# Accumulator bank assignment for the opening projections of the stick-breaking attention phase

A Trainium2 kernel in Tile, reviewed for correctness before it was run.

## The reference

~~~python
import math
import jax, jax.numpy as jnp
from jax import lax
import numpy as np
D_MODEL = 1024
BATCH = 1
SEQ = 512
DEPTH = 2
N_A_LAYERS = DEPTH // 2
N_B_LAYERS = DEPTH - N_A_LAYERS
SSM_EXPAND = 2
SSM_D_INNER = SSM_EXPAND * D_MODEL
SSM_HEAD_DIM = 64
SSM_HEADS = SSM_D_INNER // SSM_HEAD_DIM
SSM_GROUPS = 4
SSM_HEADS_PER_GROUP = SSM_HEADS // SSM_GROUPS
SSM_STATE = 128
SSM_CONV = 4
SSM_CHUNK = 128
SSM_CONV_DIM = SSM_D_INNER + 2 * SSM_GROUPS * SSM_STATE
SSM_IN_DIM = 2 * SSM_D_INNER + 2 * SSM_GROUPS * SSM_STATE + SSM_HEADS
SB_HEADS = 16
SB_HEAD_DIM = 64
SB_WIDTH = SB_HEADS * SB_HEAD_DIM
SB_BLOCK = 128
D_FF = 2816
FFN_CONV = 3
PLE_DIM = 256
NORM_EPS = 1e-6
SSM_NORM_EPS = 1e-5
kernel_name = "yoco_mamba2_stickbreak_hybrid"
def rms_norm(x, gain, eps=NORM_EPS):
    xf = x.astype(jnp.float32)
    y = xf * lax.rsqrt(jnp.mean(xf * xf, axis=-1, keepdims=True) + eps)
    return (y * gain.astype(jnp.float32)).astype(x.dtype)
def causal_depthwise_conv(u, w, b):
    k = w.shape[0]
    out = lax.conv_general_dilated(
        u, w[:, None, :].astype(u.dtype), window_strides=(1,), padding=[(k - 1, 0)],
        dimension_numbers=("NWC", "WIO", "NWC"), feature_group_count=u.shape[-1])
    return out + b.astype(u.dtype)
def ssd_chunked(x, dt, a, b_mat, c_mat):
    bsz, seq = x.shape[0], x.shape[1]
    nc, L = seq // SSM_CHUNK, SSM_CHUNK
    G, R, P, N = SSM_GROUPS, SSM_HEADS_PER_GROUP, SSM_HEAD_DIM, SSM_STATE
    xr = (x * dt[..., None]).reshape(bsz, nc, L, G, R, P)
    br = b_mat.reshape(bsz, nc, L, G, N)
    cr = c_mat.reshape(bsz, nc, L, G, N)
    a_dt = (dt * a).reshape(bsz, nc, L, G, R).transpose(0, 1, 3, 4, 2)
    a_cs = jnp.cumsum(a_dt, axis=-1)
    tri = jnp.tril(jnp.ones((L, L), dtype=bool))
    decay_in = jnp.exp(jnp.where(tri, a_cs[..., :, None] - a_cs[..., None, :], -jnp.inf))
    cb = jnp.einsum("bclgn,bcsgn->bcgls", cr, br)
    y_diag = jnp.einsum("bcgls,bcgrls,bcsgrp->bclgrp", cb, decay_in, xr)
    decay_states = jnp.exp(a_cs[..., -1:] - a_cs)
    states = jnp.einsum("bclgn,bcgrl,bclgrp->bcgrpn", br, decay_states, xr)
    states = jnp.concatenate([jnp.zeros_like(states[:, :1]), states], axis=1)
    chunk_sum = jnp.pad(a_cs[..., -1].transpose(0, 2, 3, 1), ((0, 0), (0, 0), (0, 0), (1, 0)))
    chunk_cs = jnp.cumsum(chunk_sum, axis=-1)
    tri_c = jnp.tril(jnp.ones((nc + 1, nc + 1), dtype=bool))
    decay_chunk = jnp.exp(jnp.where(tri_c, chunk_cs[..., :, None] - chunk_cs[..., None, :], -jnp.inf))
    new_states = jnp.einsum("bgrzc,bcgrpn->bzgrpn", decay_chunk, states)
    prev_states = new_states[:, :-1]
    y_off = jnp.einsum("bclgn,bcgrpn,bcgrl->bclgrp", cr, prev_states, jnp.exp(a_cs))
    return (y_diag + y_off).reshape(bsz, seq, SSM_HEADS, P)
def mamba2_mixer(h, in_proj, conv_w, conv_b, dt_bias, a_log, d_skip, norm_w, out_proj):
    bsz, seq, _ = h.shape
    zxbcdt = h @ in_proj
    z = zxbcdt[..., :SSM_D_INNER]
    xbc = zxbcdt[..., SSM_D_INNER:SSM_D_INNER + SSM_CONV_DIM]
    dt_raw = zxbcdt[..., SSM_D_INNER + SSM_CONV_DIM:]
    xbc = jax.nn.silu(causal_depthwise_conv(xbc, conv_w, conv_b)).astype(jnp.float32)
    xs = xbc[..., :SSM_D_INNER].reshape(bsz, seq, SSM_HEADS, SSM_HEAD_DIM)
    bm = xbc[..., SSM_D_INNER:SSM_D_INNER + SSM_GROUPS * SSM_STATE].reshape(bsz, seq, SSM_GROUPS, SSM_STATE)
    cm = xbc[..., SSM_D_INNER + SSM_GROUPS * SSM_STATE:].reshape(bsz, seq, SSM_GROUPS, SSM_STATE)
    dt = jax.nn.softplus(dt_raw.astype(jnp.float32) + dt_bias.astype(jnp.float32))
    a = -jnp.exp(a_log.astype(jnp.float32))
    y = ssd_chunked(xs, dt, a, bm, cm) + xs * d_skip.astype(jnp.float32)[:, None]
    g = (y.reshape(bsz, seq, SSM_D_INNER) * jax.nn.silu(z.astype(jnp.float32))).reshape(bsz, seq, SSM_GROUPS, -1)
    g = g * lax.rsqrt(jnp.mean(g * g, axis=-1, keepdims=True) + SSM_NORM_EPS)
    g = g.reshape(bsz, seq, SSM_D_INNER) * norm_w.astype(jnp.float32)
    return g.astype(h.dtype) @ out_proj
def stick_breaking_attention(q, k, v):
    seq = q.shape[1]
    scale = SB_HEAD_DIM ** -0.5
    outs = []
    for blk in range(seq // SB_BLOCK):
        q0 = blk * SB_BLOCK
        q1 = q0 + SB_BLOCK
        z = jnp.einsum("bthd,bshd->bhts", q[:, q0:q1], k[:, :q1]).astype(jnp.float32) * scale
        causal = (q0 + jnp.arange(SB_BLOCK))[:, None] > jnp.arange(q1)[None, :]
        log_beta = jax.nn.log_sigmoid(z)
        log_keep = jnp.where(causal, jax.nn.log_sigmoid(-z), 0.0)
        log_rest = lax.cumsum(log_keep, axis=3, reverse=True) - log_keep
        w = jnp.where(causal, jnp.exp(log_beta + log_rest), 0.0)
        outs.append(jnp.einsum("bhts,bshd->bthd", w.astype(v.dtype), v[:, :q1]))
    return jnp.concatenate(outs, axis=1)
def conv_glu_ffn(h, w_up, conv_w, conv_b, w_down):
    u = causal_depthwise_conv(h @ w_up, conv_w, conv_b)
    gate, val = jnp.split(u, 2, axis=-1)
    return (jax.nn.silu(gate) * val) @ w_down
def per_layer_embedding(h, p_i, norm_gain, w_gate, w_proj):
    gate = jax.nn.sigmoid(rms_norm(h, norm_gain) @ w_gate)
    return gate * (p_i @ w_proj)
def setup_inputs(seed: int = 0) -> dict:
    key = jax.random.key(seed)
    ks = iter(jax.random.split(key, 32))
    def normal(shape, scale):
        return scale * jax.random.normal(next(ks), shape, jnp.float32)
    def gain(shape):
        return 1.0 + normal(shape, 0.02)
    x = normal((BATCH, SEQ, D_MODEL), 1.0)
    p = normal((DEPTH, BATCH, SEQ, PLE_DIM), 1.0)
    attn_norm = gain((DEPTH, D_MODEL))
    ffn_norm = gain((DEPTH, D_MODEL))
    ple_norm = gain((DEPTH, D_MODEL))
    ssm_in_proj = normal((N_A_LAYERS, D_MODEL, SSM_IN_DIM), D_MODEL ** -0.5)
    ssm_conv_w = normal((N_A_LAYERS, SSM_CONV, SSM_CONV_DIM), SSM_CONV ** -0.5)
    ssm_conv_b = normal((N_A_LAYERS, SSM_CONV_DIM), 0.01)
    u = jax.random.uniform(next(ks), (N_A_LAYERS, SSM_HEADS), jnp.float32)
    dt0 = jnp.exp(u * (math.log(0.1) - math.log(0.001)) + math.log(0.001))
    ssm_dt_bias = dt0 + jnp.log(-jnp.expm1(-dt0))
    ssm_a_log = jnp.log(jax.random.uniform(next(ks), (N_A_LAYERS, SSM_HEADS), jnp.float32, 1.0, 16.0))
    ssm_d = 1.0 + normal((N_A_LAYERS, SSM_HEADS), 0.1)
    ssm_norm = gain((N_A_LAYERS, SSM_D_INNER))
    ssm_out_proj = normal((N_A_LAYERS, SSM_D_INNER, D_MODEL), SSM_D_INNER ** -0.5)
    kv_norm = gain((D_MODEL,))
    w_kv = normal((D_MODEL, 2 * SB_WIDTH), D_MODEL ** -0.5)
    w_q = normal((N_B_LAYERS, D_MODEL, SB_WIDTH), D_MODEL ** -0.5)
    w_o = normal((N_B_LAYERS, SB_WIDTH, D_MODEL), SB_WIDTH ** -0.5)
    ffn_up = normal((DEPTH, D_MODEL, 2 * D_FF), D_MODEL ** -0.5)
    ffn_conv_w = normal((DEPTH, FFN_CONV, 2 * D_FF), FFN_CONV ** -0.5)
    ffn_conv_b = normal((DEPTH, 2 * D_FF), 0.01)
    ffn_down = normal((DEPTH, D_FF, D_MODEL), D_FF ** -0.5)
    ple_gate = normal((DEPTH, D_MODEL, D_MODEL), D_MODEL ** -0.5)
    ple_proj = normal((DEPTH, PLE_DIM, D_MODEL), PLE_DIM ** -0.5)
    final_norm = gain((D_MODEL,))
    return {"x": x, "p": p, "attn_norm": attn_norm, "ffn_norm": ffn_norm, "ple_norm": ple_norm,
            "ssm_in_proj": ssm_in_proj, "ssm_conv_w": ssm_conv_w, "ssm_conv_b": ssm_conv_b,
            "ssm_dt_bias": ssm_dt_bias, "ssm_a_log": ssm_a_log, "ssm_d": ssm_d,
            "ssm_norm": ssm_norm, "ssm_out_proj": ssm_out_proj, "kv_norm": kv_norm, "w_kv": w_kv,
            "w_q": w_q, "w_o": w_o, "ffn_up": ffn_up, "ffn_conv_w": ffn_conv_w,
            "ffn_conv_b": ffn_conv_b, "ffn_down": ffn_down, "ple_gate": ple_gate,
            "ple_proj": ple_proj, "final_norm": final_norm}
def reference(x, p, attn_norm, ffn_norm, ple_norm, ssm_in_proj, ssm_conv_w, ssm_conv_b,
              ssm_dt_bias, ssm_a_log, ssm_d, ssm_norm, ssm_out_proj, kv_norm, w_kv,
              w_q, w_o, ffn_up, ffn_conv_w, ffn_conv_b, ffn_down, ple_gate, ple_proj,
              final_norm):
    bsz, seq, _ = x.shape
    h = x
    k_shared = None
    v_shared = None
    for i in range(DEPTH):
        hn = rms_norm(h, attn_norm[i])
        if i < N_A_LAYERS:
            mix = mamba2_mixer(hn, ssm_in_proj[i], ssm_conv_w[i], ssm_conv_b[i], ssm_dt_bias[i],
                               ssm_a_log[i], ssm_d[i], ssm_norm[i], ssm_out_proj[i])
        else:
            j = i - N_A_LAYERS
            q = (hn @ w_q[j]).reshape(bsz, seq, SB_HEADS, SB_HEAD_DIM)
            o = stick_breaking_attention(q, k_shared, v_shared)
            mix = o.reshape(bsz, seq, SB_WIDTH) @ w_o[j]
        h = h + mix
        h = h + conv_glu_ffn(rms_norm(h, ffn_norm[i]), ffn_up[i], ffn_conv_w[i], ffn_conv_b[i], ffn_down[i])
        h = h + per_layer_embedding(h, p[i], ple_norm[i], ple_gate[i], ple_proj[i])
        if i == N_A_LAYERS - 1:
            kv = rms_norm(h, kv_norm) @ w_kv
            k_shared = kv[..., :SB_WIDTH].reshape(bsz, seq, SB_HEADS, SB_HEAD_DIM)
            v_shared = kv[..., SB_WIDTH:].reshape(bsz, seq, SB_HEADS, SB_HEAD_DIM)
    return rms_norm(h, final_norm)
_drawn_inputs = setup_inputs
def setup_inputs(seed=0):
    import zlib
    import numpy as np
    out = dict(_drawn_inputs(seed))
    spreads = {}
    factors = {'ffn_norm': 4.099,
     'ple_norm': 64.0,
     'ssm_conv_b': 4.947,
     'ssm_norm': 3.84,
     'kv_norm': 21.193,
     'ffn_conv_b': 8.0,
     'final_norm': 8.49}
    for name, (base, spread) in spreads.items():
        noise = np.random.default_rng([zlib.crc32(name.encode()), seed]).standard_normal(out[name].shape)
        drawn = base * np.exp(spread * noise) if base else spread * noise
        out[name] = __import__('jax').numpy.asarray(drawn.astype(out[name].dtype))
    for name, factor in factors.items():
        out[name] = (out[name] * factor).astype(out[name].dtype)
    return out
~~~

## The kernel before

This version deadlocked:

~~~text
DeadlockException: Deadlock detected!
Tile acc_6616 (needed by I-6624, InstMatmult from kernel.py::173) is waiting for a slot of tag 'acc' (without tag= or offset=, a tile's tag is its name) of pool 'ps_att' (bufs=2); all of that tag's slots are held by acc_6534, acc_6566.
Tile whi_6762 (needed by I-6764, InstTensorCopy from kernel.py::80) is waiting for a slot of tag 'whi' (without tag= or offset=, a tile's tag is its name) of pool 'wp' (bufs=3); all of that tag's slots are held by whi_6538, whi_6570, whi_6620.
Tile raw_7026 (needed by I-7027, InstDMACopy from kernel.py::65) is waiting for a slot of tag 'raw' (without tag= or offset=, a tile's tag is its name) of pool 'wp' (bufs=3); all of that tag's slots are held by raw_6759, raw_6797, raw_6831.
If the tiles on a line above must be live at the same time, raise bufs= for their tag or give some of them another tag.
  line 872, in kernel: with _tile.TileContext(nc) as tc:
~~~

~~~python
from contextlib import ExitStack, nullcontext
from functools import partial
import numpy as np
import concourse.bass as bass
import concourse.tile as tile
from concourse import mybir
from concourse._compat import with_exitstack
F32 = mybir.dt.float32
F32R = mybir.dt.float32r
AF = mybir.ActivationFunctionType
ALU = mybir.AluOpType
P = 128
T = 512
NCH = 4
KD = 8
NG = 4
NHEAD = 32
PRI = 60
MASKED = -(2.0 ** 100)
def _plan():
    def full(name, kt, ms):
        return [(name, k, m) for m in ms for k in range(kt)]
    o = full("in", 8, list(range(32, 40)) + [16, 17, 18, 19, 20])
    for q in range(11):
        o += full("in", 8, [q, 21 + q])
    o += full("in", 8, range(11, 16))
    o += [("out", k, m) for m in range(3) for k in range(8)]
    o += [("out", k, m) for m in range(3) for k in range(8, 12)] + full("out", 12, [3])
    o += [("out", k, m) for m in range(4) for k in range(12, 16)]
    o += full("out", 16, range(4, 8))
    for i in "01":
        o += full("up" + i, 8, [f for j in range(22) for f in (j, 22 + j)])
        o += full("dn" + i, 22, range(8))
        o += full("pp" + i, 2, range(8))
        o += full("pg" + i, 8, range(8))
        if i == "0":
            for p in range(8):
                o += full("k", 8, [p]) + full("v", 8, [p]) + full("q", 8, [p])
            o += full("o", 6, range(2)) + [("o", 6, m) for m in range(2)] + full("o", 7, [2, 3, 4, 5])
            o += [("o", 7, m) for m in range(6)] + full("o", 8, [6, 7])
    assert len(o) % 8 == 0
    return o
PLAN = _plan()
NUNIT = len(PLAN) // 8
PRM = {}
_o = 0
for _n, _w in (
    ("fn0", 8), ("pn0", 8), ("an1", 8), ("fn1", 8), ("pn1", 8), ("kvn", 8), ("fin", 8),
    ("scw", 96), ("scb", 24), ("fcw0", 132), ("fcb0", 44), ("fcw1", 132), ("fcb1", 44),
    ("snw", 16), ("dsk", 16), ("dtb", 32), ("alog", 32),
):
    PRM[_n] = (_o, _o + _w)
    _o += _w
NPRM = _o
class Weights:
    def __init__(self, nc, pool, src, ahead=2):
        self.nc, self.pool, self.src, self.ahead = nc, pool, src, ahead
        self.units, self.made, self.pos, self.gains = {}, 0, 0, {}
    def make(self, u, between=None):
        nc = self.nc
        raw = self.pool.tile([P, 8, P], F32, tag="raw", name="raw", bufs=3)
        cuts = 2 if u < 1 else 1
        parts = [slice(c * 8 // cuts, (c + 1) * 8 // cuts) for c in range(cuts)]
        for c, part in enumerate(parts):
            nc.sync.dma_start(
                out=raw[:, part].rearrange("p k m -> p (k m)"),
                in_=self.src[u][:, c * KD * P // cuts:(c + 1) * KD * P // cuts],
            )
            if between:
                between()
        name = PLAN[8 * u][0]
        if name in self.gains:
            nc.gpsimd.tensor_tensor(
                out=raw, in0=raw, in1=self.gains[name].unsqueeze(2).to_broadcast([P, 8, P]), op=ALU.mult
            )
        hi = self.pool.tile([P, 8, P], F32R, tag="whi", name="whi", bufs=3)
        lo = self.pool.tile([P, 8, P], F32R, tag="wlo", name="wlo", bufs=3)
        for c, part in enumerate(parts):
            e = nc.gpsimd if name == "in" and (u == 0 and c or 2 < u and (u < 16 or u % 2)) else nc.vector
            nc.scalar.copy(out=hi[:, part], in_=raw[:, part])
            e.tensor_tensor(out=lo[:, part], in0=raw[:, part], in1=hi[:, part].bitcast(F32), op=ALU.subtract)
        self.units[u] = (hi, lo)
    def next(self, what):
        assert PLAN[self.pos] == what, (PLAN[self.pos], what)
        u, i = divmod(self.pos, 8)
        while self.made < min(NUNIT, u + 1 + self.ahead):
            self.make(self.made)
            self.made += 1
        self.pos += 1
        hi, lo = self.units[u]
        return hi[:, i], lo[:, i]
@with_exitstack
def tile_yoco(ctx: ExitStack, tc: tile.TileContext, xT, pT, prm, cst, csb, wdt, wts, out, dbg=None):
    nc = tc.nc
    V, G, A, PE = nc.vector, nc.gpsimd, nc.scalar, nc.tensor
    const = ctx.enter_context(tc.tile_pool(name="const", bufs=1))
    wp = ctx.enter_context(tc.tile_pool(name="wp", bufs=3))
    sb = ctx.enter_context(tc.tile_pool(name="sb", bufs=1))
    dram = ctx.enter_context(tc.tile_pool(name="dram", bufs=1, space=bass.MemoryType.DRAM))
    banks = [ExitStack()]
    def psum(name):
        banks[0].close()
        banks[0] = ExitStack()
        banks.append(
            banks[0].enter_context(
                tc.tile_pool(name=name, bufs=1, space=bass.MemoryType.PSUM, reuse_waits="tile")
            )
        )
        n_acc = 2 if name == "ps_att" else 3
        banks[1:] = [banks[-1], n_acc, {"ps_att": 4}.get(name, 5)]
    psum("ps")
    ctx.callback(lambda: banks[0].close())
    ctx.enter_context(tc.manual_schedule(engines={mybir.EngineType.PE}))
    def H(dt=F32, shape=(P, T), name="h"):
        return sb.tile(list(shape), dt, tag="H", name=name, bufs=44)
    def S(tag, bufs, dt=F32, name=None):
        return sb.tile([P, T], dt, tag=tag, name=name or tag, bufs=bufs)
    def acc_bank(name="acc"):
        return banks[1].tile([P, T], F32, tag="acc", name=name, bufs=banks[2])
    def aux_bank(name="aux"):
        return banks[1].tile([P, T], F32, tag="aux", name=name, bufs=banks[3])
    def two_banks(name):
        return banks[1].tile([P, 2, T], F32, tag="two", name=name, bufs=1)
    wg = const.tile([P, KD + KD * NHEAD], F32, name="wg")
    nc.sync.dma_start(out=wg, in_=wdt)
    ga, wd = wg[:, 0:KD], wg[:, KD:].rearrange("p (k m) -> p k m", k=KD)
    wdr = const.tile([P, KD, 2 * NHEAD], F32R, name="wdr")
    A.copy(out=wdr[:, :, 0:NHEAD], in_=wd)
    V.tensor_tensor(
        out=wdr[:, :, NHEAD:], in0=wd, in1=wdr[:, :, 0:NHEAD].bitcast(F32), op=ALU.subtract
    )
    xt, xl = [], iter(range(KD))
    def load_x():
        for _ in range(KD // 2):
            x_k = sb.tile([P, T], F32, tag="X", name="x_k", bufs=8)
            nc.sync.dma_start(out=x_k, in_=xT[:, next(xl)])
            xt.append(x_k)
    wt = Weights(nc, wp, wts)
    wt.make(0, load_x)
    wt.made = 1
    pm = const.tile([P, NPRM], F32, name="pm")
    ct = const.tile([P, 288], F32, name="ct")
    ident, tri, id2 = ct[:, 0:128], ct[:, 128:256], ct[:, 256:288]
    onesr = const.tile([P, P], F32R, name="onesr")
    ones = onesr.bitcast(F32)
    mhalf = const.tile([P, 4], F32, name="mhalf")
    G.memset(mhalf, -0.5)
    def par(n):
        return pm[:, PRM[n][0]:PRM[n][1]]
    hi_act = [None]
    def split(src, gain=None, hi_eng="a", lo_eng="v", hi=None, lo=None):
        hi = hi or H(F32R, name="hi")
        lo = lo or H(F32R, name="lo")
        if gain is None:
            (A.copy if hi_eng == "a" else V.tensor_copy)(out=hi, in_=src)
            (V if lo_eng == "v" else G).tensor_tensor(out=lo, in0=src, in1=hi.bitcast(F32), op=ALU.subtract)
        else:
            if hi_eng == "a":
                hi_act[0] = A.activation(out=hi, in_=src, func=AF.Identity, scale=gain)
            else:
                V.tensor_scalar(out=hi, in0=src, scalar1=gain, scalar2=None, op0=ALU.mult)
            V.scalar_tensor_tensor(
                out=lo, in0=src, scalar=gain, in1=hi.bitcast(F32), op0=ALU.mult, op1=ALU.subtract
            )
        return hi, lo
    def product(acc, name, m, ks, rhs, start=True, stop=True, hooks=None):
        ks = list(ks)
        for n, k in enumerate(ks):
            if hooks and n in hooks:
                hooks[n]()
            wh, wl = wt.next((name, k, m))
            xh, xl = rhs[k]
            PE.matmul(acc, lhsT=wl, rhs=xh, start=start and n == 0, stop=False)
            PE.matmul(acc, lhsT=wh, rhs=xl, start=False, stop=False)
            PE.matmul(acc, lhsT=wh, rhs=xh, start=False, stop=stop and n == len(ks) - 1)
    class Norm:
        def __init__(self, n, eps, kt, late=False):
            self.n, self.eps, self.kt, self.k, self.r = n, eps, kt, 0, None
            self.late, self.acc = late, S("acc_sq", 1)
        def add(self, src, cuts=1):
            last = self.k == self.kt - 1
            t = self.acc if self.k == 0 else S("sq", 2)
            for c in range(cuts):
                cs = slice(c * T // cuts, (c + 1) * T // cuts)
                A.activation(out=t[:, cs], in_=src[:, cs], func=AF.Square)
            self.sq = t
            if self.k and not (last and self.late):
                G.tensor_tensor(out=self.acc, in0=self.acc, in1=t, op=ALU.add)
            self.k += 1
        def sums(self):
            pt = aux_bank("nsum")
            for n, a in enumerate([self.acc, self.sq] if self.late else [self.acc]):
                for c in range(NCH):
                    PE.matmul(
                        pt[:, c:c + 1], lhsT=a[:, c * P:(c + 1) * P], rhs=ones[:, 0:1],
                        start=n == 0 and c == 0, stop=n == int(self.late) and c == NCH - 1, skip_group_check=True,
                    )
            with tc.high_priority(offset=100):
                self.scales(pt)
        def scales(self, pt):
            ms = const.tile([P, NCH], F32, tag="ms", name="ms", bufs=2)
            V.tensor_scalar(
                out=ms, in0=pt[:, 0:NCH], scalar1=1.0 / self.n, scalar2=self.eps, op0=ALU.mult, op1=ALU.add
            )
            G.tensor_tensor(out=ms, in0=ms, in1=mhalf, op=ALU.pow)
            cut = [slice(c * P, (c + 1) * P) for c in range(NCH)]
            if self.late:
                self.dg = [S("dg", 2)]
                for c, cs in enumerate(cut):
                    if c % 2:
                        A.activation(out=self.dg[0][:, cs], in_=ident, func=AF.Identity, scale=ms[:, c:c + 1])
                    else:
                        V.tensor_scalar(
                            out=self.dg[0][:, cs], in0=ident, scalar1=ms[:, c:c + 1], scalar2=None, op0=ALU.mult
                        )
                return
            hi, lo = self.dg = S("dg", 2, F32R), S("dg", 2, F32R)
            for c, cs in enumerate(cut):
                V.tensor_scalar(out=hi[:, cs], in0=ident, scalar1=ms[:, c:c + 1], scalar2=None, op0=ALU.mult)
                V.scalar_tensor_tensor(
                    out=lo[:, cs], in0=ident, scalar=ms[:, c:c + 1], in1=hi[:, cs].bitcast(F32),
                    op0=ALU.mult, op1=ALU.subtract,
                )
        def spread(self):
            self.pr = aux_bank("nspr")
            for n, a in enumerate(self.dg):
                PE.matmul(
                    self.pr, lhsT=ones if self.late else onesr, rhs=a, start=n == 0, stop=n == len(self.dg) - 1
                )
            self.r = S("r", 2)
            A.copy(out=self.r, in_=self.pr)
    def residual(k, acc, norm, gain):
        V.tensor_tensor(out=xt[k], in0=acc, in1=xt[k], op=ALU.add)
        r = split(xt[k], gain)
        norm.add(xt[k])
        return r
    LO = [slice(0, 64), slice(64, 128)]
    n0 = Norm(1024, 1e-6, KD)
    xg = []
    for k in range(KD):
        xg.append(split(xt[k], ga[:, k:k + 1], hi_eng="va"[k % 2]))
    last_hi = hi_act[0]
    dt_ps = aux_bank()
    b0 = acc_bank()
    for k in range(KD):
        for i in range(2):
            PE.matmul(
                dt_ps[0:64], lhsT=wdr[:, k], rhs=xg[k][i], start=k == 0 and i == 0, stop=k == KD - 1 and i == 1,
            )
        product(b0, "in", 32, [k], xg, start=k == 0, stop=k == KD - 1)
    for k in range(KD):
        with tc.issue_after(last_hi.ins) if k > 2 else nullcontext():
            n0.add(xt[k])
    nc.sync.dma_start(out=ct, in_=cst)
    nc.sync.dma_start(out=pm, in_=prm)
    V.tensor_scalar(out=onesr, in0=ident, scalar1=0.0, scalar2=1.0, op0=ALU.mult, op1=ALU.add)
    for a in (par("scw"), par("scb")):
        V.tensor_scalar(out=a, in0=a, scalar1=0.5, scalar2=None, op0=ALU.mult)
    for i in "01":
        cw = par("fcw" + i).rearrange("p (j two k) -> p j two k", two=2, k=3)[:, :, 0]
        cb = par("fcb" + i).rearrange("p (j two) -> p j two", two=2)[:, :, 0]
        V.tensor_scalar(out=cw, in0=cw, scalar1=0.5, scalar2=None, op0=ALU.mult)
        V.tensor_scalar(out=cb, in0=cb, scalar1=0.5, scalar2=None, op0=ALU.mult)
    def conv(acc, r, w, b, taps, f):
        t = S("t", 2)
        V.tensor_tensor(out=t, in0=acc, in1=r, op=ALU.mult)
        c = S("c", 3)
        A.activation(
            out=c, in_=t, func=AF.Identity, scale=w[:, f * taps + taps - 1:f * taps + taps], bias=b[:, f:f + 1]
        )
        for s in range(1, taps):
            i = f * taps + taps - 1 - s
            V.scalar_tensor_tensor(
                out=c[:, s:], in0=t[:, :T - s], scalar=w[:, i:i + 1], in1=c[:, s:], op0=ALU.mult, op1=ALU.add
            )
        return c
    def xbc_ps(f, hooks=None):
        acc = acc_bank()
        product(acc, "in", 16 + f, range(KD), xg, hooks=hooks)
        return acc
    def xbc(f, acc=None):
        acc = acc or xbc_ps(f)
        with tc.high_priority(offset=PRI):
            return silu_conv(f, acc)
    def silu_conv(f, acc):
        c = conv(acc, n0.r, par("scw"), par("scb"), 4, f)
        th = S("th", 1)
        A.activation(out=th, in_=c, func=AF.Tanh)
        o = H(name="xbc") if f < 16 else sb.tile([P, T], F32, tag="X", name="bc", bufs=8)
        V.scalar_tensor_tensor(out=o, in0=th, scalar=1.0, in1=c, op0=ALU.add, op1=ALU.mult)
        return o
    b1 = xbc_ps(17)
    b2 = xbc_ps(18, hooks={0: n0.sums, 6: n0.spread})
    dtr = S("e", 3, name="dtr")
    with tc.high_priority(offset=200):
        V.tensor_tensor(out=dtr[0:64], in0=dt_ps[0:64], in1=n0.r[0:64], op=ALU.mult)
    bT = [xbc(16, b0), xbc(17, b1), xbc(18, b2)]
    tok = H(shape=(P, 4, P), name="tok")
    dt, acs, dst, esum = (tok[:, i] for i in range(4))
    tmp = S("d", 6, name="tmp").rearrange("p (i m) -> p i m", m=P)
    xd, u, sx, q_ = (tmp[:, i] for i in range(4))
    tm2 = S("d", 6, name="tm2").rearrange("p (i m) -> p i m", m=P)
    s2, mx, ea, adt = (tm2[:, i] for i in range(4))
    def dt_part1():
        pt = aux_bank()
        for c in range(NCH):
            PE.matmul(
                pt[:, c * 32:(c + 1) * 32], lhsT=dtr[0:64, c * P:(c + 1) * P], rhs=id2[0:64], start=True, stop=True
            )
        with tc.high_priority(offset=400):
            dt_chain(pt)
    def dt_chain(pt):
        V.tensor_tensor(
            out=xd.rearrange("p (c h) -> p c h", c=NCH), in0=pt[:, 0:P].rearrange("p (c h) -> p c h", c=NCH),
            in1=par("dtb").unsqueeze(1).to_broadcast([P, NCH, NHEAD]), op=ALU.add,
        )
        V.tensor_scalar(out=mx, in0=xd, scalar1=0.0, scalar2=None, op0=ALU.max)
        V.scalar_tensor_tensor(out=u, in0=mx, scalar=-2.0, in1=xd, op0=ALU.mult, op1=ALU.add)
        A.activation(out=u, in_=u, func=AF.Exp)
        V.tensor_scalar(out=sx, in0=u, scalar1=2.0, scalar2=None, op0=ALU.add)
        V.reciprocal(out=sx, in_=sx)
        V.tensor_tensor(out=sx, in0=sx, in1=u, op=ALU.mult)
        V.tensor_tensor(out=s2, in0=sx, in1=sx, op=ALU.mult)
        V.tensor_scalar(out=q_, in0=s2, scalar1=1.0 / 15, scalar2=None, op0=ALU.mult)
        for k in (13, 11, 9, 7, 5, 3):
            V.scalar_tensor_tensor(out=q_, in0=q_, scalar=1.0 / k, in1=s2, op0=ALU.add, op1=ALU.mult)
        V.scalar_tensor_tensor(out=q_, in0=q_, scalar=1.0, in1=sx, op0=ALU.add, op1=ALU.mult)
        V.scalar_tensor_tensor(out=dt, in0=q_, scalar=2.0, in1=mx, op0=ALU.mult, op1=ALU.add)
        A.activation(out=ea[:, 0:NHEAD], in_=par("alog"), func=AF.Exp)
        V.scalar_tensor_tensor(
            out=adt.rearrange("p (c h) -> p c h", c=NCH), in0=dt.rearrange("p (c h) -> p c h", c=NCH), scalar=-1.0,
            in1=ea[:, 0:NHEAD].unsqueeze(1).to_broadcast([P, NCH, NHEAD]), op0=ALU.mult, op1=ALU.mult,
        )
    def dt_part2():
        pa = aux_bank()
        PE.matmul(pa[:, 0:P], lhsT=tri, rhs=adt, start=True, stop=True)
        PE.matmul(pa[:, P:2 * P], lhsT=ones, rhs=adt, start=True, stop=True)
        V.tensor_copy(out=acs, in_=pa[:, 0:P])
        V.tensor_tensor(out=dst, in0=pa[:, P:2 * P], in1=acs, op=ALU.subtract)
        A.activation(out=dst, in_=dst, func=AF.Exp)
        A.activation(out=esum, in_=pa[:, P:2 * P], func=AF.Exp)
    rows = dram.tile([NHEAD, T], F32, name="rows")
    def dt_part3():
        pr = aux_bank()
        for c in range(NCH):
            PE.transpose(out=pr[0:NHEAD, c * P:(c + 1) * P], in_=acs[:, c * 32:(c + 1) * 32], identity=ident)
        rs = S("t", 2, name="rs")
        V.tensor_copy(out=rs[0:NHEAD], in_=pr[0:NHEAD])
        nc.sync.dma_start(out=rows, in_=rs[0:NHEAD])
    bT.append(xbc(19, xbc_ps(19, hooks={3: dt_part1})))
    cT = [xbc(20), xbc(21), xbc(22, xbc_ps(22, hooks={6: dt_part2})), xbc(23, xbc_ps(23, hooks={4: dt_part3}))]
    def heads(a, g):
        return lambda c: a[:, c * 32 + g * 8:c * 32 + g * 8 + 8].unsqueeze(2).to_broadcast([P, 8, 64])
    def v8(a):
        return a.rearrange("p (h d) -> p h d", h=8)
    xs = {}
    GRP, ROWS, PAIR = {}, {}, {}
    def grp_a(g):
        pcb = aux_bank("pcb")
        for c in range(NCH):
            cs = slice(c * P, (c + 1) * P)
            PE.matmul(pcb[:, cs], lhsT=bT[g][:, cs], rhs=cT[g][:, cs], start=True, stop=True)
        cb = H(name="cb")
        V.tensor_tensor(
            out=cb.rearrange("p (c l) -> p c l", c=NCH), in0=pcb.rearrange("p (c l) -> p c l", c=NCH),
            in1=tri.unsqueeze(1).to_broadcast([P, NCH, P]), op=ALU.mult,
        )
        pb = aux_bank("pb")
        for c in range(NCH - 1):
            PE.transpose(out=pb[:, c * P:(c + 1) * P], in_=bT[g][:, c * P:(c + 1) * P], identity=ident)
        btok = H(name="btok")
        A.copy(out=btok[:, 0:3 * P], in_=pb[:, 0:3 * P])
        GRP[g] = dict(cb=cb, btok=btok, xr=[], xrd=[], prev=[None])
    def grp_x(g, c):
        px = aux_bank("px")
        for j in range(4):
            PE.transpose(out=px[:, j * P:(j + 1) * P], in_=xs[4 * g + j][:, c * P:(c + 1) * P], identity=ident)
        x_c = H(name="xr")
        with tc.high_priority(offset=150):
            V.tensor_tensor(out=v8(x_c), in0=v8(px), in1=heads(dt, g)(c), op=ALU.mult)
            GRP[g]["xr"].append(x_c)
            if c < NCH - 1:
                xd_c = H(name="xrd")
                G.tensor_tensor(out=v8(xd_c), in0=v8(x_c), in1=heads(dst, g)(c), op=ALU.mult)
                GRP[g]["xrd"].append(xd_c)
    def grp_s(g, c):
        G_ = GRP[g]
        pst = aux_bank("pst")
        PE.matmul(pst, lhsT=G_["btok"][:, c * P:(c + 1) * P], rhs=G_["xrd"][c], start=True, stop=True)
        st = H(name="st")
        if c == 0:
            A.copy(out=st, in_=pst)
        else:
            G.tensor_tensor(out=v8(st), in0=v8(G_["prev"][c]), in1=heads(esum, g)(c), op=ALU.mult)
            V.tensor_tensor(out=st, in0=pst, in1=st, op=ALU.add)
        G_["prev"].append(st)
    def load_rows(q):
        ROWS[q] = []
        for h in (2 * q, 2 * q + 1):
            d = S("d", 6)
            nc.sync.dma_start(out=d, in_=rows[h:h + 1].to_broadcast([P, T]))
            ROWS[q].append(d)
    def pair_a(q):
        g, j = divmod(q, 4)
        cb = GRP[g]["cb"]
        mts = []
        e = S("e", 3)
        for i in range(2):
            h = 2 * q + i
            d = ROWS[q][i]
            A.activation(out=e[LO[i], P:], in_=d[LO[i], P:], func=AF.Exp)
            for c in range(NCH):
                cs = slice(c * P, (c + 1) * P)
                A.activation(
                    out=d[:, cs], in_=d[:, cs], func=AF.Relu, scale=-1.0, bias=acs[:, c * 32 + h:c * 32 + h + 1]
                )
            A.activation(out=d, in_=d, func=AF.Exp, scale=-1.0)
            (G if i else V).tensor_tensor(out=d, in0=d, in1=cb, op=ALU.mult)
            mts.append(d)
        PAIR[q] = (mts, e)
    def pair_b(q, sz):
        g, j = divmod(q, 4)
        mts, e = PAIR.pop(q)
        xr, prev = GRP[g]["xr"], GRP[g]["prev"]
        py = aux_bank("py")
        for c in range(NCH):
            for i in range(2):
                PE.matmul(
                    py[i * 64:(i + 1) * 64, c * P:(c + 1) * P], lhsT=xr[c][:, (2 * j + i) * 64:(2 * j + i + 1) * 64],
                    rhs=mts[i][:, c * P:(c + 1) * P], start=True, stop=True,
                )
        po = aux_bank("po")
        for c in range(1, NCH):
            cs = slice(c * P, (c + 1) * P)
            PE.matmul(po[:, cs], lhsT=prev[c][:, j * P:(j + 1) * P], rhs=cT[g][:, cs], start=True, stop=True)
        V.tensor_tensor(out=e[:, P:], in0=po[:, P:], in1=e[:, P:], op=ALU.mult)
        y = H(name="y")
        V.scalar_tensor_tensor(
            out=y, in0=xs[q], scalar=par("dsk")[:, q:q + 1], in1=py, op0=ALU.mult, op1=ALU.add
        )
        G.tensor_tensor(out=y[:, P:], in0=y[:, P:], in1=e[:, P:], op=ALU.add)
        V.scalar_tensor_tensor(out=y, in0=sz, scalar=0.5, in1=y, op0=ALU.mult, op1=ALU.mult)
        return y
    def z_tile(q, hooks=None):
        acc = acc_bank()
        product(acc, "in", q, range(KD), xg, hooks=hooks)
        t = S("t", 2)
        V.tensor_tensor(out=t, in0=acc, in1=n0.r, op=ALU.mult)
        th = S("th", 1)
        A.activation(out=th, in_=t, func=AF.Tanh, scale=0.5)
        o = H(name="sz")
        V.scalar_tensor_tensor(out=o, in0=th, scalar=1.0, in1=t, op0=ALU.add, op1=ALU.mult)
        return o
    gn = [None] * 16
    gts, gnorm = {}, {}
    def grp_norm(g):
        for j in range(4):
            f = 4 * g + j
            V.scalar_tensor_tensor(
                out=gts[f], in0=gts[f], scalar=par("snw")[:, f:f + 1], in1=gnorm[g].r, op0=ALU.mult, op1=ALU.mult
            )
            if dbg:
                dbg("g", f, gts[f])
            gn[f] = split(gts[f], hi=S("ot", 8, F32R) if f < 8 else None)
    for j in range(4):
        xs[j] = xbc(j)
        if j == 1:
            load_rows(0)
            load_rows(1)
        if j == 2:
            grp_a(0)
    xs[4] = xbc(4)
    pair_a(0)
    szs = {}
    accs = []
    nrm = Norm(1024, 1e-6, KD)
    for q in range(16):
        g, j = divmod(q, 4)
        if j == 0:
            gnorm[g] = Norm(512, 1e-5, 4)
        if 0 < q < 15:
            load_rows(q + 1)
        hk = {7: gnorm[g - 1].spread} if j == 1 and g else None
        if q == 0:
            hk = {n: partial(grp_x, 0, c) for c, n in enumerate((4, 5, 6, 7))}
        if q < 11:
            szs[q] = z_tile(q, hooks=hk)
        elif q < 13:
            szs[2 * q - 11] = z_tile(2 * q - 11)
        elif q == 13:
            szs[15] = z_tile(15, hooks=hk)
        else:
            accs.append(acc_bank())
            product(accs[-1], "out", q - 13, range(8), gn, stop=False)
        if j == 1 and g:
            grp_norm(g - 1)
        if j == 0 and g:
            grp_s(g, 0)
        if q < 15:
            pair_a(q + 1)
        if j == 0:
            if g:
                grp_s(g, 1)
        if j == 1 and g < 3:
            grp_a(g + 1)
        hx = {3: partial(grp_s, g, 2)} if j == 0 else None
        if q == 0:
            hx = {n: partial(grp_s, 0, c) for c, n in enumerate((3, 5, 7))}
        if j == 3 and g < 3:
            hx = {n: partial(grp_x, g + 1, c) for c, n in enumerate((3, 5, 6, 7))}
        if q < 11:
            xs[q + 5] = xbc(q + 5, xbc_ps(q + 5, hooks=hx))
        elif q < 13:
            szs[2 * q - 10] = z_tile(2 * q - 10, hooks=hx)
        if j == 0 and g:
            gnorm[g - 1].sums()
        gts[q] = pair_b(q, szs.pop(q))
        gnorm[g].add(gts[q])
        if q == 13:
            accs.append(acc_bank())
            product(accs[-1], "out", 0, range(8), gn, stop=False)
    for k in range(KD):
        xt[k] = sb.tile([P, T], F32, tag="X", name="x_k", bufs=8)
        nc.sync.dma_start(out=xt[k], in_=xT[:, k])
    product(accs[0], "out", 0, range(8, 12), gn, start=False, stop=False)
    product(accs[1], "out", 1, range(8, 12), gn, start=False, stop=False)
    product(accs[2], "out", 2, range(8, 12), gn, start=False, stop=False, hooks={0: gnorm[3].sums})
    accs.append(aux_bank("acc3"))
    product(accs[3], "out", 3, range(12), gn, stop=False, hooks={2: gnorm[3].spread})
    grp_norm(3)
    xg = []
    def res_out(m, acc):
        xg.append(residual(m, acc, nrm, par("fn0")[:, m:m + 1]))
        if dbg:
            dbg("x1", m, xt[m])
    for m in range(4):
        product(accs[m], "out", m, range(12, 16), gn, start=False)
        res_out(m, accs[m])
    for m in range(4, KD):
        acc = acc_bank()
        product(acc, "out", m, range(16), gn)
        res_out(m, acc)
    def layer_tail(i, xg, nrm, nrm_next, next_split):
        h, cs, wait = [], [], []
        def glu(acc, f):
            cs.append(conv(acc, nrm.r, par(f"fcw{i}"), par(f"fcb{i}"), 3, f))
            if f % 2:
                c0, c1 = cs[-2:]
                th = S("th", 1)
                A.activation(out=th, in_=c0, func=AF.Tanh)
                V.scalar_tensor_tensor(out=th, in0=th, scalar=1.0, in1=c0, op0=ALU.add, op1=ALU.mult)
                hf = S("d", 6, name="hf")
                G.tensor_tensor(out=hf, in0=th, in1=c1, op=ALU.mult)
                h.append(split(hf))
        for f in range(44):
            acc = acc_bank()
            m = f // 2 + 22 * (f % 2)
            product(acc, f"up{i}", m, range(KD), xg, hooks={0: {7: nrm.sums}, 1: {6: nrm.spread}}.get(f))
            wait.append((acc, f))
            if f >= 1:
                for a_ in wait:
                    glu(*a_)
                wait = []
        nrm = Norm(1024, 1e-6, KD)
        pk = []
        for k in range(2):
            p_k = S("e", 3, name="p_k") if k else S("t", 2, name="p_k")
            nc.sync.dma_start(out=p_k, in_=pT[i][:, k])
            hi, lo = S("d", 6, F32R, name="ph"), S("d", 6, F32R, name="pl")
            A.copy(out=hi, in_=p_k)
            V.tensor_tensor(out=lo, in0=p_k, in1=hi.bitcast(F32), op=ALU.subtract)
            pk.append((hi, lo))
        xg = []
        for m in range(KD):
            acc = acc_bank()
            product(acc, f"dn{i}", m, range(22), h)
            xg.append(residual(m, acc, nrm, par(f"pn{i}")[:, m:m + 1]))
            if dbg:
                dbg(f"xf{i}", m, xt[m])
        pp = []
        for m in range(KD):
            acc = acc_bank()
            product(acc, f"pp{i}", m, range(2), pk)
            pp_m = H(name="pp")
            A.copy(out=pp_m, in_=acc)
            pp.append(pp_m)
        nrm.sums()
        res = []
        for m in range(KD):
            acc = acc_bank()
            product(acc, f"pg{i}", m, range(KD), xg, hooks={6: nrm.spread} if m == 0 else None)
            t = S("t", 2)
            cuts = 1 if next_split or m < KD - 1 else 2
            for c in range(cuts):
                cs = slice(c * T // cuts, (c + 1) * T // cuts)
                V.tensor_tensor(out=t[:, cs], in0=acc[:, cs], in1=nrm.r[:, cs], op=ALU.mult)
                A.activation(out=t[:, cs], in_=t[:, cs], func=AF.Tanh, scale=0.5)
            for c in range(cuts):
                cs = slice(c * T // cuts, (c + 1) * T // cuts)
                V.scalar_tensor_tensor(
                    out=t[:, cs], in0=t[:, cs], scalar=1.0, in1=pp[m][:, cs], op0=ALU.add, op1=ALU.mult
                )
                V.scalar_tensor_tensor(
                    out=xt[m][:, cs], in0=t[:, cs], scalar=0.5, in1=xt[m][:, cs], op0=ALU.mult, op1=ALU.add
                )
            if next_split:
                res.append(split(xt[m]))
            nrm_next.add(xt[m], cuts)
            if not next_split:
                res.append(H(name="xo"))
                A.activation(out=res[m], in_=xt[m], func=AF.Identity, scale=par("fin")[:, m:m + 1])
            if dbg:
                dbg(f"xp{i}", m, xt[m])
        return res
    n_kv = Norm(1024, 1e-6, KD)
    wt.gains = {"q": par("an1"), "k": par("kvn"), "v": par("kvn")}
    xg = layer_tail(0, xg, nrm, n_kv, True)
    psum("ps_att")
    cbt = S("d", 6, name="cbt")
    nc.sync.dma_start(out=cbt, in_=csb)
    cr = H(F32R, name="cr")
    A.copy(out=cr, in_=cbt)
    ntri, nones, mask = cr[:, 0:128], cr[:, 128:256], cr[:, 256:512]
    identr = const.tile([P, P], F32R, name="identr")
    A.copy(out=identr, in_=ident)
    qs, ks, vs = {}, {}, {}
    def proj(name, m, hooks=None):
        acc = acc_bank()
        product(acc, name, m, range(KD), xg, hooks=hooks)
        return acc
    def qk_split(dst, p, acc, scale):
        t = S("t", 2)
        V.scalar_tensor_tensor(out=t, in0=acc, scalar=scale, in1=n_kv.r, op0=ALU.mult, op1=ALU.mult)
        dst[p] = split(t)
    def v_evac(p, acc):
        t = S("t", 2, name="v")
        V.tensor_tensor(out=t, in0=acc, in1=n_kv.r, op=ALU.mult)
        vs[p] = t
    def v_split(p):
        t = vs[p]
        pv = acc_bank("pv")
        for c in range(NCH):
            PE.transpose(out=pv[:, c * P:(c + 1) * P], in_=t[:, c * P:(c + 1) * P], identity=ident)
        pv4 = pv.rearrange("p (c i d) -> p c i d", c=NCH, i=2)
        vs[p] = []
        for i in range(2):
            vv = H(F32R, shape=(P, NCH, 2, 64), name="vv")
            A.copy(out=vv[:, :, 0], in_=pv4[:, :, i])
            V.tensor_tensor(out=vv[:, :, 1], in0=pv4[:, :, i], in1=vv[:, :, 0].bitcast(F32), op=ALU.subtract)
            vs[p].append(vv)
    PARTS = [[(0, 2, 0), (1, 2, 256)], [(0, 3, 0), (0, 1, 128)], [(1, 3, 0), (1, 1, 128)], [(0, 0, 0)], [(1, 0, 0)]]
    TURNS = [(0, 1, 3), (2, 0, 4)]
    def scores(p):
        two = two_banks("z")
        zs = [two[:, :, 0:256]] + [aux_bank("z") for _ in range(4)]
        ones_by = {}
        for n, parts in enumerate(PARTS):
            if n == 0:
                for i in range(2):
                    PE.matmul(two[:, i, 0:P], lhsT=identr, rhs=mask[:, 0:P], start=True, stop=False, skip_group_check=True)
                    ones_by[n, i] = two[:, i]
            elif n < 3:
                z = zs[n]
                PE.matmul(
                    z.rearrange("p (a b) -> p a b", b=P)[:, 0:2], lhsT=identr,
                    rhs=mask.rearrange("p (a b) -> p a b", b=P), start=True, stop=False, skip_group_check=True,
                )
            else:
                PE.matmul(zs[n][:, 0:P], lhsT=identr, rhs=mask[:, 0:P], start=True, stop=False, skip_group_check=True)
        todo = []
        for i in range(2):
            at = 0
            for n in TURNS[i]:
                own = [(b, c0 if n else 0) for h, b, c0 in PARTS[n] if h == i]
                for m, (km, qm) in enumerate(((0, 0), (0, 1), (1, 0))):
                    for b, c0 in own:
                        w = T - b * P
                        todo.append((at, i, n, km, qm, b, c0, w, m == 2))
                        at += w
        for at, i, n, km, qm, b, c0, w, last in sorted(todo):
            PE.matmul(
                ones_by.get((n, i), zs[n])[:, c0:c0 + w], lhsT=ks[p][km][LO[i], b * P:(b + 1) * P],
                rhs=qs[p][qm][LO[i], b * P:], start=False, stop=last, skip_group_check=True,
            )
        return zs
    def like(n, t):
        return t.rearrange("p (a b) -> p a b", a=2) if n == 0 else t
    def att_a(p):
        es, sp = {}, {}
        zs = scores(p)
        for n in (2, 0, 1, 3, 4):
            e = es[n] = S("d", 6, name="e") if n < 3 else S("c", 3, name="e")
            A.activation(out=like(n, e), in_=zs[n], func=AF.Abs)
            last = A.activation(out=e, in_=e, func=AF.Exp, scale=-1.0)
        with tc.issue_after(last.ins):
            for n in (2, 0, 1, 3, 4):
                ln = A.activation(out=es[n], in_=es[n], func=AF.Ln, bias=1.0)
        for n in (2, 0, 1, 3, 4):
            e = es[n]
            V.scalar_tensor_tensor(
                out=like(n, e), in0=zs[n], scalar=0.0, in1=like(n, e), op0=ALU.max, op1=ALU.add
            )
            hi, lo = H(F32R, name="sh"), H(F32R, name="sl")
            V.tensor_copy(out=hi, in_=e)
            G.tensor_tensor(out=lo, in0=e, in1=hi.bitcast(F32), op=ALU.subtract)
            sp[n] = (hi, lo)
        return zs, sp, ln
    def att_b(p, zs, sp, ln):
        s2, sa, sc = sp[0], sp[1], sp[2]
        more = {
            1: [(384, 512, sa, 0), (256, 512, s2, 0)],
            0: [(128, 256, sa, 0), (384, 512, sc, 0)],
            2: [(384, 512, sc, 0), (256, 512, s2, 256)],
            3: [(128, 512, sa, 128), (256, 512, s2, 0), (384, 512, sa, 0)],
            4: [(128, 512, sc, 128), (256, 512, s2, 256), (384, 512, sc, 0)],
        }
        ws = {}
        for n in (1, 0, 2, 3, 4):
            z = zs[n]
            if n:
                mm = [(z, ntri, s_) for s_ in sp[n]]
                for c0, c1, t_, f0 in more[n]:
                    mm += [(z[:, c0:c1], nones, s_[:, f0:f0 + c1 - c0]) for s_ in t_]
            else:
                mm = [(z[:, i], ntri, s_[:, i * 256:(i + 1) * 256]) for s_ in sp[n] for i in range(2)]
                for c0, c1, t_, f0 in more[n]:
                    i, c = divmod(c0, 256)
                    mm += [(z[:, i, c:c + c1 - c0], nones, s_[:, f0:f0 + c1 - c0]) for s_ in t_]
            for k, (o_, l_, r_) in enumerate(mm):
                PE.matmul(o_, lhsT=l_, rhs=r_, start=False, stop=k == len(mm) - 1, skip_group_check=True)
            w = S("c", 3, name="w")
            with tc.issue_after(ln.ins):
                A.activation(out=like(n, w), in_=z, func=AF.Exp)
            hi, lo = H(F32R, name="wh"), H(F32R, name="wl")
            A.copy(out=hi, in_=w)
            V.tensor_tensor(out=lo, in0=w, in1=hi.bitcast(F32), op=ALU.subtract)
            ws[n] = (hi, lo)
        return ws
    o_t = []
    def att_c(p, ws, bank=acc_bank):
        ot = S("e", 3)
        for i in range(2):
            po = bank("pav")
            mm = []
            for b, t_, f0 in ((0, ws[3 + i], 0), (1, ws[1 + i], 128), (2, ws[0], i * 256), (3, ws[1 + i], 0)):
                mm += [(po[:, b * P:], vs[p][i][:, b], s_[:, f0:f0 + T - b * P]) for s_ in t_]
            for n, (o_, l_, r_) in enumerate(mm):
                PE.matmul(
                    o_, lhsT=l_.rearrange("p a d -> p (a d)"), rhs=r_, start=n == 0, stop=n == len(mm) - 1,
                )
            tp = S("th", 1, name="tp")
            with tc.high_priority(offset=300):
                A.copy(out=tp[0:64], in_=po[64:128])
                V.tensor_tensor(out=ot[LO[i]], in0=po[0:64], in1=tp[0:64], op=ALU.add)
        if dbg:
            dbg("o", p, ot)
        o_t.append(split(ot, lo=S("ot", 8, F32R)))
    ka = proj("k", 0)
    va = proj("v", 0, hooks={2: n_kv.sums})
    qa = proj("q", 0, hooks={1: n_kv.spread})
    qk_split(ks, 0, ka, 1.0)
    v_evac(0, va)
    qk_split(qs, 0, qa, 0.125)
    v_split(0)
    ws = None
    for p in range(8):
        zz = att_a(p)
        if p < 7:
            ka = proj("k", p + 1)
            with tc.high_priority(offset=200):
                qk_split(ks, p + 1, ka, 1.0)
        if p:
            att_c(p - 1, ws)
        if p < 7:
            va = proj("v", p + 1)
            with tc.high_priority(offset=200):
                v_evac(p + 1, va)
            qa = proj("q", p + 1, hooks={5: partial(v_split, p + 1)})
            with tc.high_priority(offset=200):
                qk_split(qs, p + 1, qa, 0.125)
        else:
            accs = []
            for m in range(2):
                accs.append(acc_bank())
                product(accs[m], "o", m, range(6), o_t, stop=False)
        ws = att_b(p, *zz)
    for m in range(2):
        product(accs[m], "o", m, [6], o_t, start=False, stop=False)
    two = two_banks("acc_o")
    for m in range(2, 6):
        accs.append(aux_bank("acc_o") if m < 4 else two[:, m - 4])
        product(accs[m], "o", m, range(7), o_t, stop=False)
        if m == 4:
            att_c(7, ws, aux_bank)
    nrm = Norm(1024, 1e-6, KD)
    xg = []
    for m in range(KD):
        if m < 6:
            acc = accs[m]
            product(acc, "o", m, [7], o_t, start=False)
        else:
            acc = acc_bank()
            product(acc, "o", m, range(KD), o_t)
        xg.append(residual(m, acc, nrm, par("fn1")[:, m:m + 1]))
        if dbg:
            dbg("x4", m, xt[m])
    psum("ps_end")
    n_f = Norm(1024, 1e-6, KD, late=True)
    xo = layer_tail(1, xg, nrm, n_f, False)
    n_f.sums()
    n_f.spread()
    for k in range(KD):
        g = k in (1, 4, 6)
        (G if g else V).tensor_tensor(out=xo[k], in0=xo[k], in1=n_f.r if g else n_f.pr, op=ALU.mult)
        nc.sync.dma_start(out=out[:, k], in_=xo[k])
def _feat(v):
    return np.ascontiguousarray(v.reshape(-1, P, *v.shape[1:]).swapaxes(0, 1)).reshape(P, -1)
def _layout(i):
    a = {k: np.asarray(v) for k, v in i.items()}
    d = {}
    d["xT"] = np.ascontiguousarray(a["x"][0].T.reshape(KD, P, T).transpose(1, 0, 2))
    d["pT"] = np.ascontiguousarray(a["p"][:, 0].transpose(0, 2, 1).reshape(2, 2, P, T).transpose(0, 2, 1, 3))
    up_order = [o for j in range(22) for o in (j, 22 + j)]
    cols = []
    for l in range(2):
        cols += [_feat(a["attn_norm"][l])] if l else []
        cols += [_feat(a["ffn_norm"][l]), _feat(a["ple_norm"][l])]
    cols += [_feat(a["kv_norm"]), _feat(a["final_norm"])]
    cols += [_feat(a["ssm_conv_w"][0].T), _feat(a["ssm_conv_b"][0])]
    for l in range(2):
        cw = a["ffn_conv_w"][l].T.reshape(44, P, 3)[up_order].reshape(-1, 3)
        cb = a["ffn_conv_b"][l].reshape(44, P)[up_order].reshape(-1)
        cols += [_feat(cw), _feat(cb)]
    cols += [_feat(a["ssm_norm"][0]), _feat(np.repeat(a["ssm_d"][0], 64))]
    cols += [np.broadcast_to(a["ssm_dt_bias"][0], (P, 32)), np.broadcast_to(a["ssm_a_log"][0], (P, 32))]
    d["prm"] = np.ascontiguousarray(np.concatenate(cols, axis=1))
    r = np.arange(P)
    ident = np.eye(P, dtype=np.float32)
    tri = (r[:, None] <= r[None, :]).astype(np.float32)
    id2 = ((r[:, None] % 32 == np.arange(32)[None, :]) & (r[:, None] < 64)).astype(np.float32)
    d["cst"] = np.concatenate([ident, tri, id2], axis=1)
    ntri = -(r[:, None] >= r[None, :]).astype(np.float32)
    mask = np.where(r[:, None] >= r[None, :], np.float32(MASKED), np.float32(0.0)).astype(np.float32)
    d["csb"] = np.concatenate([ntri, -np.ones((P, P), np.float32), mask, mask], axis=1)
    w = a["ssm_in_proj"][0]
    d["wdt"] = np.concatenate([_feat(a["attn_norm"][0]), _feat(w[:, 5120:])], axis=1)
    mats = {
        "in": w[:, :5120],
        "out": a["ssm_out_proj"][0], "q": a["w_q"][0], "k": a["w_kv"][:, :1024], "v": a["w_kv"][:, 1024:],
        "o": a["w_o"][0],
    }
    for l in range(2):
        mats[f"up{l}"], mats[f"dn{l}"] = a["ffn_up"][l], a["ffn_down"][l]
        mats[f"pg{l}"], mats[f"pp{l}"] = a["ple_gate"][l], a["ple_proj"][l]
    wts = np.empty((NUNIT, P, 8, P), np.float32)
    for n, (name, k, m) in enumerate(PLAN):
        wts[n // 8, :, n % 8] = mats[name][k * P:(k + 1) * P, m * P:(m + 1) * P]
    d["wts"] = wts.reshape(NUNIT, P, 8 * P)
    return d
_ORDER = ["xT", "pT", "prm", "cst", "csb", "wdt", "wts"]
def kernel(**inputs):
    import concourse.bacc as _bacc
    import concourse.tile as _tile
    from concourse.bass_utils import run_bass_kernel_spmd as _run
    lay = _layout(inputs)
    nc = _bacc.Bacc("TRN2", target_bir_lowering=False, num_devices=1)
    arrays, args = {}, []
    for name in _ORDER:
        arrays[f"in_{name}"] = lay[name]
        args.append(nc.dram_tensor(f"in_{name}", lay[name].shape, F32, kind="ExternalInput").ap())
    args.append(nc.dram_tensor("out_0", (P, KD, T), F32, kind="ExternalOutput").ap())
    with _tile.TileContext(nc) as tc:
        tile_yoco(tc, *args)
    r = _run(nc, [arrays], core_ids=[0])
    got = np.asarray(r.results[0]["out_0"])
    return np.ascontiguousarray(got.transpose(2, 1, 0).reshape(1, T, KD * P))
~~~

## The change

The attention phase runs with two `acc` banks, four `aux` banks and one double-bank score tile, filling all eight PSUM banks. The three opening projections (k, v, q of head pair 0) must all stay in PSUM until the shared norm scale `n_kv.r` exists, and that scale is itself produced by matmuls placed inside the v and q projections. `proj` therefore gains a `bank` argument, and the first k projection takes an `aux` bank, which is idle until the first scores. The steady-state loop keeps its bank use.

~~~diff
--- before.py
+++ after.py
@@ -623,10 +623,10 @@
     ntri, nones, mask = cr[:, 0:128], cr[:, 128:256], cr[:, 256:512]
     identr = const.tile([P, P], F32R, name="identr")
     A.copy(out=identr, in_=ident)
     qs, ks, vs = {}, {}, {}
-    def proj(name, m, hooks=None):
-        acc = acc_bank()
+    def proj(name, m, hooks=None, bank=acc_bank):
+        acc = bank()
         product(acc, name, m, range(KD), xg, hooks=hooks)
         return acc
     def qk_split(dst, p, acc, scale):
         t = S("t", 2)
@@ -754,9 +754,9 @@
                 V.tensor_tensor(out=ot[LO[i]], in0=po[0:64], in1=tp[0:64], op=ALU.add)
         if dbg:
             dbg("o", p, ot)
         o_t.append(split(ot, lo=S("ot", 8, F32R)))
-    ka = proj("k", 0)
+    ka = proj("k", 0, bank=aux_bank)
     va = proj("v", 0, hooks={2: n_kv.sums})
     qa = proj("q", 0, hooks={1: n_kv.spread})
     qk_split(ks, 0, ka, 1.0)
     v_evac(0, va)
~~~

## The check

The check is the build for the chip, then a run in the instruction-level simulator with its race detector on. The run must end, and the outputs must be finite and agree with the reference within bounds. The ways it can end:

A. it passes
B. a data race: two accesses to the same memory (SBUF, PSUM or DRAM) that nothing orders, a PSUM bank conflict among them
C. a semaphore race: a wait that different increments can meet, or an increment or clear that is not ordered with a wait and can change what the wait sees
D. deadlock or hang: instructions wait on each other for ever, whether the build finds the cycle, the simulator stops, or the run times out
E. NaN or inf turns up in an output or on the way
F. wrong values: finite, but they differ from the reference by more than the check allows
G. a read of memory that was never written or still holds another tile's data, or an access out of bounds
H. the build refuses the kernel: no space, an operand or instruction that the hardware rules do not allow, or a check of the builder such as low-precision accumulation
I. the chip stops the program with an error

## The review, before the run

**Old cycle.** `qa` needed a third `acc` slot while `ka` and `va` held both. Both are evacuated with `in1=n_kv.r`, and `n_kv.r` comes from `n_kv.spread`, hooked after the first matmuls of `qa`. PE runs in program order, so nothing could move. The `whi` and `raw` lines of the report follow from that stall.

**Opening, after the change.**
- `aux` holds `ka`, `nsum` and `nspr`, three of four slots. `acc` holds `va` and `qa`, two of two.
- `spread` can now issue, so `r` exists and `qk_split(ks, 0, ka, 1.0)` and `v_evac(0, va)` free their banks. `pv` takes the slot of `va`.
- Tag `t` (2 slots) takes k, v, q. The q tile waits only for the split of the k tile, which needs no later PE work.
- `scores(0)` wants all four `aux` slots. `ka`, `nsum` and `nspr` are read by V, V and A with no dependence on later matmuls.

**`acc` in the loop (2 slots).** The order for p≥1 is ka, pav0, pav1, va, qa, pv.
- pav1 needs ka or pav0 freed; evacuating ka takes one `t` slot. The previous q and v tiles are already split or transposed by then.
- va needs pav0 freed and qa needs pav1 or va freed. Both `pav` tiles are freed by `A.copy(out=tp...)` and the V add.
- pv, inside qa at hook 5, needs va freed by `v_evac`, issued earlier.
- The next ka needs qa or pv freed. The `t` tile of qa waits on the k or v tile, and v is released by the transposes.
- At p=7 pav0 and pav1 are followed by the two `o` accumulators, held to the end. `att_c(7, ws, aux_bank)` then uses `aux`: two `acc_o` plus two `pav` make four.
- For m=6,7 `acc_bank` waits on `residual` of m=0,1, whose products are already issued.

**`H` (44 slots), worst trip p=6.**
- Before `att_c(5)`: xg 16, cr 1, vs[5] and vs[6] 4, ws[5] 10, five `o_t` highs, total 36. Eight remain for the ten `sp` tiles.
- The last pair waits for `att_c(5)`. That needs only `scores(6)`, the k projection and `pav` banks, none of which needs the missing pair.
- Afterwards: 16+1+2+10+2+6+2+2 = 41, which fits.
- `ws` overflows briefly, but the matmuls of `att_b` need only `sp` and the z banks, so `sp` drains and `ws` follows.

**Tags `c`, `d`, `e`, `th`.** `w` tiles precede the next trip's e3/e4 in code order, and each is released by its own split. No loop back through PE was found.

**PSUM contents.** Total is 2+4+2 = 8 banks. Each z bank opens with a mask matmul at `start=True`, which clears the written-bits of the bank. Later `start=False` matmuls add under the mask and overwrite the rest, the behaviour the Trainium skill's PSUM page describes. `two[:, i, 256:]` is neither written nor read.

**Row tiles.** Heads use partitions 0–63 and 64–127 and could run concurrently. `TURNS` gives head 0 the order 0, 1, 3 and head 1 the order 2, 0, 4. Tile 0 keeps the heads in separate banks, so no bank is shared.

**Ordering.** Reads and writes of the moved `ka` bank go through a pool tile, so Tile adds the waits, and the pool transition uses `reuse_waits="tile"`.

**Values.** `more` was checked block by block: for head 0 block 1, columns 384:512 take block 3 and columns 256:512 take block 2. Masked scores of -2^100 give softplus 0 and weight 0, with no inf. The change moves no arithmetic.

**Plan order.** k, v, q per pair and the 6/7/8-wide `o` pieces match `PLAN`. The assertion in `next` already ran in the earlier trace.

**Least trust.** The steady loop with only two `acc` slots and `H` beyond capacity. The earlier build never scheduled past the opening, so its slot use and numerics have no run behind them.

Chances: A 77%, B 3%, C 1%, D 9%, E 1%, F 4%, G 1%, H 3%, I 1%.

Forecast: A

## The result

The version passed the check. It also gave the right result on a Trainium2 chip.

## Why

**The earlier failure, placed in code.** The opening runs `ka = proj("k", 0)`, then `va = proj("v", 0, hooks={2: n_kv.sums})`, then `qa = proj("q", 0, hooks={1: n_kv.spread})`. The tool's numbers fit these three calls if tiles and instructions share one running count.

- One `proj` that makes one gained weight unit takes 32 numbers: one `acc` tile, 7 for the unit, 24 matmuls. From `acc_6534` to `acc_6566` is 32.
- From `acc_6566` to `acc_6616` is 50. The extra 18 are `sums`: the `nsum` tile, 4 matmuls, `ms`, 2 ops on it, 2 `dg` tiles and 8 ops. Within the projections, only `va` hooks `sums`.
- `I-6624` is 8 after `acc_6616`, so it is the first matmul of `qa`.

The holders `ka` and `va` therefore precede the waiter `qa` in code. They are released by `qk_split` and `v_evac`, which read `n_kv.r`. That tile is written after the matmul in `spread`, and PE, under `manual_schedule`, meets that matmul after `I-6624`. The cycle is `qa` to `ka`/`va` to `n_kv.r` to `spread` to `qa`.

**Why the change opens it.** `ka = proj("k", 0, bank=aux_bank)` leaves `va` and `qa` as the only `acc` tiles before `spread`, two for two slots. `aux` receives `ka`, `nsum` and `nspr`, three for four slots. `spread` can issue and `r` is written. `qk_split(ks, 0, ka, 1.0)` then frees `ka`, and `v_evac(0, va)` frees `va` for `pv`.

**The cost of the borrowed bank.** `scores(0)` needs four `aux` tiles, but one slot is idle and the other three have readers earlier in code: the `scalar_tensor_tensor` in `qk_split`, the first op of `scales`, and `A.copy(out=self.r, in_=self.pr)`. None needs a score matmul. Had `qa` and `va` been moved to `aux` as well, the order `ka`, `va`, `nsum`, `qa`, `nspr` would fill all four slots. Only `nsum` could free one before `r` exists, which is just enough for `nspr`. Another long-lived `aux` tile there would close the cycle again (not run).

**The loop.** Only two `acc` slots serve `ka`, two `pav`, `va`, `qa` and `pv` in each trip from p=1 to p=6 (p=0 has no `pav`). Each slot is freed by a reader issued before the tile that reuses it: `qk_split`, the copy and add on `po`, `v_evac`, `v_split`. This works because `n_kv.r` is already complete. In the opening, evacuation depended on `spread`, which PE met later; these trips have no such wait.

**`H`.** At p=6 the ten `sp` tiles meet 36 live tiles in 44 slots, so the last pair waits. It waits for `att_c(5)`, which frees the ten `ws` tiles. `att_c(5)` needs `pav` banks, not the missing pair, and the `ka` bank is freed by a write to tag `t`, not `H`. The passing build agrees that no cycle remains.

**Numerics.** No arithmetic moved. Each z bank opens with a `start=True` mask matmul and later ones use `start=False`. The first score matmul over a column then adds under the mask and overwrites elsewhere, as the Trainium skill's "PSUM — Partial Sum Buffer" page states for set and cleared bits.

**Not settled.** The pass does not show how much slack `H`, `c` or `aux` has. The counts come from code alone.

## On a chip

A simulator pass alone leaves open what the silicon does when the two heads' row tiles run together; the Trainium skill's "PSUM — Partial Sum Buffer" page says such writes into one bank and quadrant raise an error or give silently wrong sums. The code keeps the heads in separate banks through `PARTS` and the two halves of `two`. The reported Trainium2 run gave the right result, which closes the question of values for that run, not of timing.

## The review in hindsight

The forecast was right. The deciding step was the opening count: "`aux` holds `ka`, `nsum` and `nspr`, three of four slots. `acc` holds `va` and `qa`, two of two", followed by the check that the three `aux` readers need no later matmul before `scores(0)` takes all four.

The `H` count was also carried to the point where it overflows, and the wait was followed to a release instead of being called safe or fatal from the total alone.

One passage is thin. For `c`, `d`, `e` and `th` it says "No loop back through PE was found" without numbers. For `c`, three slots serve a trip's five `w` tiles and then the next trip's two `e` tiles. A `w` is released by its split, which needs `H`. At the end of trip 5 the live set without `sp` is 16 `xg`, 1 `cr`, 4 `vs`, 4 `ks`/`qs` and 5 `o_t`, or 30. Ten `ws` make 40 of 44, so the splits finish once PE has drained `sp`. Writing that out, and the same for the other tags, would have narrowed the doubt behind the 9% on D.

## What to carry to other kernels

When PSUM tiles wait for a scale that the same in-order PE stream still has to produce, count, tag by tag, every bank held at once from the first of those tiles up to the matmul that produces the scale, its output included. Each count must fit its tag's slots. When a tile is moved to another tag to break such a cycle, recount the receiving tag up to its next full use, and check that each borrowed slot's last reader needs nothing behind that use. A total above the slot count makes an instruction wait; to tell whether that is a deadlock, check whether the release of a slot depends on the waiter, through data, engine order or the slots of other tiles, of the same tag or another.
